# A change to a kernel

A Trainium2 kernel in raw Bass. Each change is traced through the code before it is run; then its result is given, and at the end why.

## The inputs

From the reference program:

~~~python
D_MODEL = 1024
BATCH = 1
SEQ = 256
DEPTH = 2
GRID_W = 64
CTX_LEN = 256
N_HEADS = 16
QK_NOPE = 64
QK_ROPE = 32
ROPE_FREQS = QK_ROPE // 4
V_HEAD = 64
Q_LORA = 256
KV_LORA = 128
ROPE_THETA = 10000.0
ATTN_DIM = N_HEADS * V_HEAD
SM_SCALE = (QK_NOPE + QK_ROPE) ** -0.5
Q_BLOCK = 128
F_GROUPS = 4
F_GROUP_DIM = 128
FOURIER_DIM = F_GROUPS * F_GROUP_DIM
OFF_KV = Q_LORA
OFF_KR = OFF_KV + KV_LORA
OFF_F = OFF_KR + QK_ROPE
OFF_G = OFF_F + FOURIER_DIM
IN_COLS = OFF_G + 2 * D_MODEL
D_FF = 2816
N_EXPERTS = 8
TOP_K = 2
D_FF_EXPERT = 3584
N_DENSE = (DEPTH + 1) // 2
N_MOE = DEPTH // 2
ALPHA = (2 * DEPTH) ** 0.25
BETA = (8 * DEPTH) ** -0.25
LN_EPS = 1e-6
RMS_EPS = 1e-6
kernel_name = "hybrid_mla_fnet_moe_diffusion_block"
_drawn_inputs = setup_inputs
def setup_inputs(seed: int = 0) -> dict:
    key = jax.random.key(seed)
    ks = jax.random.split(key, 32)
    def nrm(k, shape, scale):
        return jax.random.normal(k, shape, jnp.float32) * scale
    D = D_MODEL
    return {
        "x": nrm(ks[0], (BATCH, SEQ, D), 1.0),
        "c": nrm(ks[1], (BATCH, D), 1.0),
        "ctx": nrm(ks[2], (BATCH, CTX_LEN, D), 1.0),
        "c_ctx": nrm(ks[3], (D,), 1.0),
        "w_mod": nrm(ks[4], (DEPTH, D, 6 * D), 0.5 * D ** -0.5),
        "b_mod": nrm(ks[5], (DEPTH, 6 * D), 0.02),
        "w_in": nrm(ks[6], (DEPTH, D, IN_COLS), D ** -0.5),
        "g_q": 1.0 + nrm(ks[7], (DEPTH, Q_LORA), 0.02),
        "w_uq": nrm(ks[8], (DEPTH, Q_LORA, N_HEADS * (QK_NOPE + QK_ROPE)), Q_LORA ** -0.5),
        "g_kv": 1.0 + nrm(ks[9], (DEPTH, KV_LORA), 0.02),
        "w_uk": nrm(ks[10], (DEPTH, KV_LORA, N_HEADS * QK_NOPE), KV_LORA ** -0.5),
        "w_uv": nrm(ks[11], (DEPTH, KV_LORA, N_HEADS * V_HEAD), BETA * KV_LORA ** -0.5),
        "w_ao": nrm(ks[12], (DEPTH, ATTN_DIM, D), ATTN_DIM ** -0.5),
        "w_fo": nrm(ks[13], (DEPTH, FOURIER_DIM, D), BETA * FOURIER_DIM ** -0.5),
        "w_out": nrm(ks[14], (DEPTH, D, D), BETA * D ** -0.5),
        "ln1_g": 1.0 + nrm(ks[15], (DEPTH, D), 0.02),
        "ln1_b": nrm(ks[16], (DEPTH, D), 0.02),
        "ln2_g": 1.0 + nrm(ks[17], (DEPTH, D), 0.02),
        "ln2_b": nrm(ks[18], (DEPTH, D), 0.02),
        "w_ff_gate": nrm(ks[19], (N_DENSE, D, D_FF), D ** -0.5),
        "w_ff_up": nrm(ks[20], (N_DENSE, D, D_FF), BETA * D ** -0.5),
        "w_ff_down": nrm(ks[21], (N_DENSE, D_FF, D), BETA * D_FF ** -0.5),
        "w_router": nrm(ks[22], (N_MOE, D, N_EXPERTS), D ** -0.5),
        "b_router": nrm(ks[23], (N_MOE, N_EXPERTS), 0.01),
        "w_e_gate": nrm(ks[24], (N_MOE, N_EXPERTS, D, D_FF_EXPERT), D ** -0.5),
        "w_e_up": nrm(ks[25], (N_MOE, N_EXPERTS, D, D_FF_EXPERT), BETA * D ** -0.5),
        "w_e_down": nrm(ks[26], (N_MOE, N_EXPERTS, D_FF_EXPERT, D), BETA * D_FF_EXPERT ** -0.5),
    }
def setup_inputs(seed=0):
    import zlib
    import numpy as np
    out = dict(_drawn_inputs(seed))
    spreads = {}
    factors = {'ctx': 8.0,
     'c_ctx': 8.0,
     'b_mod': 8.0,
     'g_q': 8.0,
     'w_uq': 8.0,
     'g_kv': 8.0,
     'w_uk': 8.0,
     'w_uv': 6.343,
     'w_ao': 6.248,
     'b_router': 57.254}
    for name, (base, spread) in spreads.items():
        noise = np.random.default_rng([zlib.crc32(name.encode()), seed]).standard_normal(out[name].shape)
        drawn = base * np.exp(spread * noise) if base else spread * noise
        out[name] = __import__('jax').numpy.asarray(drawn.astype(out[name].dtype))
    for name, factor in factors.items():
        out[name] = (out[name] * factor).astype(out[name].dtype)
    return out
~~~

## The kernel

This version passes the check below. Parts that the changes do not touch are left out, as marked.

~~~python
from contextlib import ExitStack
import numpy as np
import concourse.bass as bass
from concourse import mybir
ALU = mybir.AluOpType
ACT = mybir.ActivationFunctionType
AX = mybir.AxisListType
F32 = mybir.dt.float32
F32R = mybir.dt.float32r
I32 = mybir.dt.int32
U32 = mybir.dt.uint32
P = 128
D = 1024
KD = D // P
SEQ = 256
CTX = 256
NTOK = SEQ + CTX
TT = NTOK // P
DEPTH = 2
HEADS = 16
NOPE = 64
ROPE = 32
QK = NOPE + ROPE
VH = 64
Q_LORA = 256
KV_LORA = 128
FG = 4
FC = 128
OFF_KV = Q_LORA
# ... lines 30 to 35 stand in the diff
D_FE = 3584
SM_SCALE = float(QK) ** -0.5
ALPHA = float((2 * DEPTH) ** 0.25)
EPS = 1e-6
# ... lines 40 to 46 stand in the diff
E_SLOTS = SLOTS + 2
assert JOB_CHUNKS % E_SLOTS == 0 and JOB_CHUNKS % HIS == 0
# ... lines 49 to 94 left out
CHUNK_OF = {c: n for n, c in enumerate(JOB_ORDER)}
assert len(JOB_ORDER) == JOB_CHUNKS
def block_order(kinds):
    seen = {c: 0 for c in LIGHT}
# ... lines 99 to 106 left out
    after = [[] for _ in range(JOB_CHUNKS)]
# ... lines 108 to 152 left out
    for step in plan:
# ... lines 154 to 157 left out
        elif step[0] in ("lgate", "lup", "ldown"):
# ... lines 159 to 166 left out
RING_AT = {two: {c: n for n, c in enumerate(CHUNKS[two])} for two in PLANS}
# ... lines 168 to 171 left out
RING = {True: 9, MID: 9, False: 7}
assert all(BODY[two] % RING[two] == 0 for two in PLANS) and BODY[False] == 2 * JOB_CHUNKS
TURNS = {two: 16 * BODY[two] // RING[two] for two in PLANS}
def ring_chunks(w):
# ... lines 176 to 184 left out
    for l in range(DEPTH):
# ... lines 186 to 192 left out
        for g in range(4):
            uq = w["w_uq"][l].rearrange("(k p) n -> p k n", p=P)[:, :, g * 4 * QK:(g + 1) * 4 * QK]
            uk = w["w_uk"][l][:, g * 4 * NOPE:(g + 1) * 4 * NOPE]
            uv = w["w_uv"][l][:, g * 4 * VH:(g + 1) * 4 * VH]
# ... lines 197 to 213 left out
        if l == 0:
# ... lines 215 to 220 left out
            for half in (1, 0):
                for fg, n, cols in DOWN_CHUNKS:
                    c0 = cols[0] * 512
                    chunks.append((("fd", half, fg, cols[0]),
                                   [(0, (n, 512 * len(cols)), down[:, fg:fg + n, c0:c0 + 512 * len(cols)])]))
    return chunks
DOWN = [(0, FT % 4)] + [(f, 4) for f in range(FT % 4, FT, 4)]
assert FT % 4 == 2
DOWN_CHUNKS = [(0, 2, (0, 1))] + [(fg, 4, (dh,)) for fg, _ in DOWN[1:] for dh in range(2)]
DOWN_GROUP = [(g, i == 0 or c[0] != DOWN_CHUNKS[i - 1][0], i + 1 == len(DOWN_CHUNKS) or DOWN_CHUNKS[i + 1][0] != c[0])
              for h in range(2) for i, c in enumerate(DOWN_CHUNKS)
              for g in (h * len(DOWN) + [f for f, _ in DOWN].index(c[0]),)]
# ... lines 233 to 236 left out
MERGE = [(kind, jj) for kind in ("ga", "gf", "ao", "fo") for jj in range(4)]
GATE_BLOCKS = (4, 5, 10, 11)
EARLY_MOD = (0, 2, 1, 3)
FOURIER_MOD = {1: 4, 4: 5}
MERGE_MOD = ({2: 6, 4: 7, 6: 8, 8: 9, 10: 10, 12: 11}, {})
# ... lines 242 to 247 stand in the diff
    streams = (0, 1) if l == 0 else (1,)
    tiles, units = [], []
# ... lines 250 to 272 left out
        g, at = divmod(i, per_group)
# ... lines 274 to 279 left out
def build(nc, w, out):
    ctx = ExitStack()
    with ctx:
        def sem(name):
            return ctx.enter_context(nc.semaphore(name))
# ... lines 285 to 290 left out
        w_hi = ctx.enter_context(nc.sbuf_tensor("w_hi", [P, HIS, SLOT], F32R))
# ... lines 292 to 296 left out
        reg_q = ctx.enter_context(nc.sbuf_tensor("reg_q", [P, 12288], F32))
# ... lines 298 to 304 left out
        lat_kv = ctx.enter_context(nc.sbuf_tensor("lat_kv", [P, NTOK], F32))
        at_lat = nc.sbuf_base - 4 * NTOK
        lat_q = ctx.enter_context(nc.sbuf_tensor("lat_q", [P, 2, NTOK], F32))
# ... lines 308 to 325 left out
        psum = ctx.enter_context(nc.psum_tensor("psum", [P, 8, 512], F32))
# ... lines 327 to 333 left out
        one = const[:, C_ONE:C_ONE + 1]
# ... lines 335 to 343 left out
        rms = reg_q[:, 8192 + 3 * NTOK:8192 + 5 * NTOK].rearrange("p (m n) -> p m n", m=2)
# ... lines 345 to 361 left out
        def over(name, shape, offset):
            return nc.alloc_sbuf_tensor_at(name, shape, F32R, offset=offset)
        w_lo = over("w_lo", [P, E_SLOTS, SLOT], at_ring)
# ... lines 365 to 379 left out
        m_hi = over("m_hi", [P, KD, NTOK], at_q + 4 * 4096)
        m_lo = over("m_lo", [P, KD, NTOK], at_ht)
        xg_hi = over("xg_hi", [P, KD, P], at_a)
        xg_lo = over("xg_lo", [P, KD, P], at_a + 4 * KD * P)
        assert at_r == at_p + 4 * 1536
        at_lo = over("at_lo", [P, 2, 4, P], at_p + 4 * 1024)
        at_hi = over("at_hi", [P, 2, 4, P], at_p + 4 * 2048)
        y_hi = over("y_hi", [P, D], at_f)
        y_lo = over("y_lo", [P, D], at_f + 4 * D)
        sel_slot = over("sel_slot", [P, 2, P], at_lat)
        sel_few = over("sel_few", [P, 2, P], at_lat + 4 * 2 * P)
        xg_next = gate1[:, :, :].rearrange("p a n -> p (a n)")[:, 0:KD * HEAVY].rearrange("p (k n) -> p k n", k=KD)
        ln_last = (lat_q[:, :, :].rearrange("p a n -> p (a n)"), reg_p[:, 0:2, :].rearrange("p a n -> p (a n)"))
        more = (at_const + 4 * C_DFTC, at_x, at_v)
        assert C_DFTC + SLOT <= C_SEL
        e_more = [nc.alloc_sbuf_tensor_at(f"e_more{i}", [P, SLOT], F32, offset=o) for i, o in enumerate(more)]
        lo_more = [over(f"w_lo_more{i}", [P, SLOT], o) for i, o in enumerate(more)]
# ... lines 397 to 402 stand in the diff
        xn_2 = nc.alloc_sbuf_tensor_at("xn_2", [P, 2, D], F32, offset=at_lat)
        xn_of = [xn, reg_q[:, 10240:12288].rearrange("p (b n) -> p b n", b=2), xn_2, xn]
        at = [0]
# ... lines 406 to 414 left out
        yc_lo = over("yc_lo", [P, D], at_gate2)
        y_c = part(D)
        yc_hi = over("yc_hi", [P, D], at_q + 4 * at[0])
# ... lines 418 to 422 left out
        at[0] = 8192
# ... lines 424 to 463 left out
        over = rpart(5)
# ... lines 465 to 481 left out
        def slot_at(at, top=NSLOT - 1):
# ... lines 483 to 507 left out
        slot_free = sem("slot_free")
        hi_ok = sem("hi_ok")
        lo_dve, lo_pool = sem("lo_dve"), sem("lo_pool")
        w_used = sem("w_used")
# ... lines 512 to 516 left out
        route_in = bmod_in
        out_done = sem("out_done")
# ... lines 519 to 524 stand in the diff
        dve_own = sem("dve_own")
        act_own = sem("act_own")
# ... lines 527 to 533 left out
        rms_mm, rms_act, lat_done = sem("rms_mm"), sem("rms_act"), sem("lat_done")
        kr_perm, kr_sum = sem("kr_perm"), sem("kr_sum")
        kr_done, kr_copied = sem("kr_done"), sem("kr_copied")
        f1_mm, f1_act, f2_mm, f2_dve = sem("f1_mm"), sem("f1_act"), sem("f2_mm"), sem("f2_dve")
        fill_mm, fill_act, fill_dve = sem("fill_mm"), sem("fill_act"), sem("fill_dve")
# ... lines 539 to 575 left out
        index_of = {name: n for n, (name, _) in enumerate(chunks)}
# ... lines 577 to 581 left out
        is_split = [name[0] in SPLIT or name[:2] == ("in", 0) for name, _ in chunks]
        splits_before = [sum(is_split[:n]) for n in range(n_static + 1)]
        n_split = splits_before[n_static]
# ... lines 585 to 590 stand in the diff
            return v.rearrange("p (k n) -> p k n", k=shape[0]) if len(shape) == 2 else v
        q0 = [0, CTX]
        t0 = [0, 2]
        nq = [NTOK, SEQ]
        plans = [merged_plan(l) for l in range(DEPTH)]
# ... lines 596 to 625 left out
        def _(sp):
# ... lines 627 to 635 left out
            def load(n):
                last = n - SLOTS
                if last >= 0 and is_split[last]:
                    sp.wait_ge(w_used, splits_before[last] + 1)
                elif last >= 0:
                    sp.wait_ge(slot_free, last - splits_before[last] + 1)
                for c0, shape, src in chunks[n][1]:
                    sp.dma_start(slot_view(n, c0, shape), src).then_inc(landed[n % SLOTS], 16)
# ... lines 644 to 658 left out
            def pair_body(two, g, wides, twos, total):
# ... lines 660 to 662 left out
                for n, (c, i) in enumerate(CHUNKS[two]):
                    slot = n % RING[two]
                    if n >= RING[two]:
                        sp.wait_ge(w_used, base + (n_split + FREED_AT[two][CHUNKS[two][n - RING[two]]] + 1))
                    else:
                        left = min(BODY[k] - FREED_AT[k][CHUNKS[k][n - RING[k]]] - 1 for k in PLANS)
                        sp.wait_ge(w_used, base + (n_split - left))
# ... lines 670 to 672 left out
                    sp.dma_start(e_slot[slot], src[c][0, i]).then_inc(landed[slot], 16)
# ... lines 674 to 679 left out
            sp.wait_ge(slot_free, n_static - n_split)
            sp.wait_ge(w_used, n_split)
# ... lines 682 to 695 left out
        def _(pe):
            pending = []
            def mm(o, lhs, rhs, start, stop, sig=None, free=None, **kw):
                ins = pe.matmul(o, lhs, rhs, start=start, stop=stop, **kw)
                if free is not None:
                    pending.append(free)
                if sig is not None:
                    ins.then_inc(sig, 1)
                elif pending:
                    ins.then_inc(pending.pop(0), 1)
                return ins
            def mm3(o, lhs, rhs, start, stop, sig=None, free=None, **kw):
                mm(o, lhs[0], rhs[0], start, False, **kw)
                mm(o, lhs[0], rhs[1], False, False, **kw)
# ... lines 710 to 717 stand in the diff
                pe.wait_ge(lo_pool, q + 1)
                return parts(q, index_of[name] % SLOTS, shape)
            def arrived(name):
                n = index_of[name]
                pe.wait_ge(landed[n % SLOTS], arrive[n])
                return n
            def mod_block(b, bank=4):
# ... lines 725 to 728 left out
                for h in range(2):
                    v = slot_view(arrived(("mod", l, cb, h)), 0, (4, 512))
# ... lines 731 to 779 left out
            def project_latents():
                pe.wait_ge(ht_act, tiles_before[2] + 2)
                pe.wait_ge(ht_dve, tiles_before[2] + 2)
                for i in range(6):
# ... lines 784 to 787 left out
                    for k in range(KD):
                        last = k == KD - 1
                        mm(psum[:, 4 + i % 2, CTX:NTOK], v[:, k, c0:c0 + P], h_t[:, k, CTX:NTOK],
                           start=(k == 0), stop=last, sig=in_mm if last else None,
                           free=slot_free if last and i % 2 else None)
# ... lines 793 to 877 left out
                second(1, 2)
                second(1, 3)
# ... lines 880 to 893 stand in the diff
                        pe.wait_ge(fill_act, 28 * l + act_fills(*before))
                        if dve_fills(*before):
# ... lines 896 to 920 stand in the diff
                    pe.wait_ge(fill_dve, 20 * l + dve_fills(g, 7))
                    pe.wait_ge((kr_done, kr_copied)[g % 2], l + 1)
# ... lines 923 to 926 left out
                    mm(psum[:, 2 + c % 2, 0:nk], q_t[0:QK, g % 2, h, at_q:at_q + P], k_t[0:QK, g % 2, h, 0:nk],
# ... lines 928 to 963 left out
            def merge(l):
# ... lines 965 to 969 left out
                for u, (kind, jj) in enumerate(MERGE):
# ... lines 971 to 976 left out
                    for i in range(2):
# ... lines 978 to 982 left out
                        for k in range(kn):
# ... lines 984 to 993 left out
                            mm3(psum[:, n % 4, a:NTOK], [y[:, k, i * P:(i + 1) * P] for y in v], x,
                                start=(k == 0), stop=last, sig=g_mm if last else None,
                                free=w_used if last and i == 1 else None)
# ... lines 997 to 1020 left out
            def dense_mixer():
                first = [(0, 0), (0, 1), (1, 0)]
                def gate_up(fp, m, cols, end, between=None):
                    v = split_chunk((("fg", "fu")[m], fp), (KD, 256))
                    for i in range(2):
                        if fp >= 1 and (fp, m) not in first:
                            pe.wait_ge(fa_done, 2 * fp - 1 + i)
                        for k in range(KD):
                            last = k == KD - 1
                            mm3(psum[:, (4 if (fp, m) == (1, 0) else 2 * m) + i, cols],
                                [x[:, k, i * P:(i + 1) * P] for x in v], (h_hi[:, k, cols], h_lo[:, k, cols]),
                                start=(k == 0), stop=last, sig=(fg_mm, fu_mm)[m] if last and end else None,
                                free=w_used if last and i == 1 and end else None)
# ... lines 1034 to 1056 left out
                for hx, half in enumerate((1, 0)):
                    for i, (fg, n) in enumerate(DOWN):
# ... lines 1059 to 1063 left out
                        for dh in range(2):
# ... lines 1065 to 1070 left out
                            for f, t in order:
                                end = fg + f == FT - 1
                                cols = slice(t * P, (t + 1) * P)
                                mm3(psum[:, ff_bank(2 * half + t, dh), :],
                                    (a_hi[:, g % 2, f, cols], a_lo[:, g % 2, f, cols]), [x[:, f, w0:w0 + 512] for x in v],
                                    start=(fg + f == 0), stop=end, sig=fd_mm if end else None,
                                    free=w_used if (f, t) == order[-1] and (i or dh) else None)
# ... lines 1078 to 1108 left out
            def pair_body(two, g, twos, total):
# ... lines 1110 to 1112 left out
                def arrived_at(c, i):
                    n = ring[(c, i)]
                    slot = n % RING[two]
                    pe.wait_ge(landed[slot], turns + (per_slot[slot] + 16 * (n // RING[two] + 1)))
# ... lines 1117 to 1119 left out
                def second(t):
                    kind, fc, h = JOB_ORDER[t]
                    slot = arrived_at("e", t)
# ... lines 1123 to 1211 left out
                def light(c, kind, b):
# ... lines 1213 to 1215 left out
                    for h in range(2):
                        slot = arrived_at(c, CHUNK_OF[(kind, b, h)])
# ... lines 1218 to 1402 left out
        def _(act):
# ... lines 1404 to 1408 left out
            def mod_copy(b, bank=4):
# ... lines 1410 to 1413 left out
                act.activation(mod_pm[:, n % 2, :], psum[:, bank, :], ACT.Copy).then_inc(mod_copied, 1)
# ... lines 1415 to 1418 left out
            def split_hi(q):
                n = split_list[q]
                act.wait_ge(landed[n % SLOTS], arrive[n])
                if q >= HIS:
                    act.wait_ge(w_used, q - HIS + 1)
                size = sum(int(np.prod(shape)) for _, shape, _ in chunks[n][1])
                act.activation(w_hi[:, q % HIS, 0:size], ring[:, n % SLOTS, 0:size], ACT.Copy).then_inc(hi_ok, 1)
# ... lines 1426 to 1489 left out
            def first_hi(j):
                act.wait_ge(ht_act, j + 1)
                act.wait_ge(ht_dve, j + 1)
                act.activation(i_hi[:, 2 * j:2 * j + 2, :], h_t[:, 2 * j:2 * j + 2, :], ACT.Copy).then_inc(ihi_ok, 1)
# ... lines 1494 to 1498 left out
            split_hi(0)
# ... lines 1500 to 1502 left out
            split_hi(1)
            split_hi(2)
            def latent(l, i, bank):
                if i < 2:
                    dst, gcol, c0 = lat_q[:, i, q0[l]:NTOK], S_GQ + 2 * l + i, q0[l]
                else:
# ... lines 1509 to 1514 stand in the diff
                act.activation(rms[:, i, c0:NTOK], psum[:, 4 + i, c0:NTOK], ACT.Sqrt, bias=eps, scale=1.0 / n)\
                   .then_inc(rms_act, 1)
            def fourier_copy(l, n):
# ... lines 1518 to 1520 left out
                act.activation(dft_1[:, n % 2, :, :], psum[:, n % 2, :], ACT.Copy).then_inc(f1_act, 1)
            for l in range(DEPTH):
                a = q0[l]
                if l == 0:
                    for i in range(3):
                        act.wait_ge(in_mm, i + 1)
                        latent(0, i, i)
                        if i == 1:
                            split_hi(3)
                    root(0, 0)
                    root(0, 1)
                    for n in range(2 * FG):
# ... lines 1533 to 1538 stand in the diff
                    for i in range(6):
                        act.wait_ge(in_mm, 8 + i + 1)
                        if i < 2:
                            latent(1, i, 4 + i)
                        else:
                            act.activation(u_t[:, i - 2, CTX:NTOK], psum[:, 4 + i % 2, CTX:NTOK], ACT.Copy)\
# ... lines 1545 to 1547 left out
                    fourier_copy(1, 0)
                    fourier_copy(1, 1)
# ... lines 1550 to 1560 stand in the diff
                    n = 8 * g + i
                    if i == 4:
                        return
                    act.wait_ge(fill_mm, 32 * l + n + 1)
# ... lines 1565 to 1567 left out
                    if i == 0:
                        if g >= 1:
                            act.wait_ge(fill_dve, 20 * l + dve_fills(g - 1, 4))
                        else:
                            act.wait_ge(kr_done, l + 1)
                            act.wait_ge(kr_copied, l + 1)
                        act.activation(q_rope[:, a:NTOK], psum[:, b, a:NTOK], ACT.Copy).then_inc(fill_act, 1)
                    elif i in (1, 2):
                        h = 2 * (i - 1)
                        act.activation(q_t[0:NOPE, g % 2, h, a:NTOK], psum[0:NOPE, b, a:NTOK], ACT.Copy)\
                           .then_inc(fill_act, 1)
                    elif i in (3, 5):
                        h = 0 if i == 3 else 2
                        act.activation(k_t[0:NOPE, g % 2, h, :], psum[0:NOPE, b, :], ACT.Copy).then_inc(fill_act, 1)
# ... lines 1582 to 1593 left out
                def turned(c):
# ... lines 1595 to 1598 left out
                        act.wait_ge(pv_mm, 16 * l + u - 1)
                    act.activation(p_t[:, u % 2, h, 0:nt, qt * P:(qt + 1) * P],
# ... lines 1601 to 1606 stand in the diff
                        fill(step[1], step[2])
                    elif step[0] == "score":
# ... lines 1609 to 1614 stand in the diff
                        mod_copy((l, step[1]), 0)
                def merged_hi(jj):
                    act.wait_ge(m_done, 8 * l + 2 * jj + 2)
                    act.activation(m_hi[:, 2 * jj:2 * jj + 2, a:NTOK], merged[:, 2 * jj:2 * jj + 2, a:NTOK], ACT.Copy)\
                       .then_inc(mhi_ok, 1)
                act.wait_ge(s_mm, 64 * l + len(tiles))
                for k in range(0, KD, 2):
                    act.activation(g_hi[:, k:k + 2, a:NTOK], h_t[:, k:k + 2, a:NTOK], ACT.Copy).then_inc(ghi_ok, 1)
                act.wait_ge(pv_out, 16 * l + len(att))
                q_out = q_m + len(MERGE)
                for u, (kind, jj) in enumerate(MERGE):
# ... lines 1626 to 1632 left out
                    if u < len(O_PARTS):
                        k0, k1 = O_PARTS[u]
                        act.activation(o_hi[u][:, :, a:NTOK], attn_t[:, k0:k1, a:NTOK], ACT.Copy).then_inc(ohi_ok, 1)
                    if u == 8:
                        act.wait_ge(g_mm, 32 * l + 16)
                        act.activation(f_hi[:, :, a:NTOK], four_t[:, :, a:NTOK], ACT.Copy).then_inc(fhi_ok, 1)
# ... lines 1639 to 1654 left out
                else:
# ... lines 1656 to 1670 left out
                    for t in range(2):
# ... lines 1672 to 1678 left out
                        act.activation(h_hi[:, :, t * P:(t + 1) * P],
                                       h_ctx[:, t, :].rearrange("p (k n) -> p k n", k=KD), ACT.Copy).then_inc(ht_act, 1)
                if l == 0:
# ... lines 1682 to 1694 left out
                    def down_hi(g):
                        fg, n = DOWN[g % len(DOWN)]
                        c0 = SEQ if g < len(DOWN) else 0
                        if g >= 2:
                            act.wait_ge(w_used, q_down + DOWN_DONE[g - 2])
                        act.wait_ge(fa_done, fg + n)
                        act.activation(a_hi[:, g % 2, 0:n, :], a_t[:, fg:fg + n, c0:c0 + SEQ], ACT.Copy).then_inc(as_hi, 1)
# ... lines 1702 to 1722 left out
            act.activation(x_res[:, 2:4, :], x_res[:, 2:4, :], ACT.Copy, scale=ALPHA).then_inc(x_scaled, 1)
# ... lines 1724 to 1738 left out
            def keep(two, i):
                act.wait_ge(xm_ok, i * 2 + 2)
                act.activation(xg_hi[:, 0:4, :], xg_next[:, 0:4, 0:P], ACT.Copy).then_inc(xg_act, 1)
                if two:
                    act.wait_ge(xd_ok, i * 3 + 2)
                    act.activation(x2, xg_next[:, :, P:HEAVY], ACT.Copy).then_inc(x2_ok, 1)
            def outputs_hi(i):
                act.wait_ge(yc_ok, 3 * i + 3)
                act.wait_ge(w_ok, i + 1)
                act.activation(yc_hi[:, :], y_c, ACT.Copy, scale=w_slot[:, 1:2]).then_inc(yc_hi_ok, 1)
                for dh in range(2):
                    act.wait_ge(y_gated, 2 * i + (dh + 1))
                    act.activation(y_hi[:, dh * 512:(dh + 1) * 512], psum[:, 4 + dh, :], ACT.Copy).then_inc(yhi_ok, 1)
            def pair_body(two, g):
                base, turns = in_body(act, two, g, twos)
                j42, j7 = g * JOB_CHUNKS, g * NFC
                def split_hi_of(t):
                    n = RING_AT[two][("e", t)]
                    slot = n % RING[two]
                    act.wait_ge(landed[slot], turns + (per_slot[slot] + 16 * (n // RING[two] + 1)))
                    act.wait_ge(hi_used, j42 + (t + 2))
                    act.activation(w_hi[:, (n_split + t) % HIS, :], e_slot[slot], ACT.Copy).then_inc(hi_ok, 1)
                split_hi_of(0)
                for step in PLANS[two]:
# ... lines 1763 to 1768 left out
                    elif op == "sig":
                        fc = step[1]
                        act.wait_ge(w_used, used(two, base, "e", "gate", fc))
# ... lines 1772 to 1792 left out
                    elif op == "lup":
                        _, c, b = step
                        wide = 4 * FEW[two][c]
                        act.wait_ge(w_used, used(two, base, c, "up", b))
# ... lines 1797 to 1806 left out
                    elif op == "taken":
                        act.wait_ge(w_used, used(two, base, "e", "up", NFC - 1))
# ... lines 1809 to 1826 left out
        def _(dve):
# ... lines 1828 to 1848 left out
            def normalise(n, src, dst, sig):
# ... lines 1850 to 1853 left out
                link(dve.reciprocal(ln_rstd[:, n % 4:n % 4 + 1], ln_std[:, n % 4:n % 4 + 1]))
                dve.tensor_scalar(dst, src, ln_mv[:, n % 4, 0:1], ln_rstd[:, n % 4:n % 4 + 1],
# ... lines 1856 to 1861 stand in the diff
                size = sum(int(np.prod(shape)) for _, shape, _ in chunks[n][1])
                m = size * 3 // 4
                low(w_lo[:, n % SLOTS, 0:m], ring[:, n % SLOTS, 0:m], w_hi[:, q % HIS, 0:m]).then_inc(lo_dve, 1)
            def modulate(l, which, t, n):
                dve.wait_ge(xn_turned[1], n + 1)
                s, m = t // 2, 2 * (which - 1)
                if (l, which) == (0, 2):
                    cols = slice(t * P, (t + 1) * P)
                    dve.wait_ge(ht_act, n + 1)
                    low(h_lo[:, :, cols], h_mod[:, :, :].rearrange("p a (k n) -> p (a k) n", k=4), h_hi[:, :, cols])\
# ... lines 1872 to 1958 left out
            def first_lo(j):
                dve.wait_ge(ihi_ok, j + 1)
                low(i_lo[:, 2 * j:2 * j + 2, :], h_t[:, 2 * j:2 * j + 2, :], i_hi[:, 2 * j:2 * j + 2, :]).then_inc(ilo_ok, 1)
# ... lines 1962 to 1967 left out
            split_lo(0)
            first_lo(2)
            first_lo(3)
            split_lo(1)
            split_lo(2)
            split_lo(3)
            for l in range(DEPTH):
                a = q0[l]
                if l == 0:
# ... lines 1977 to 1980 left out
                        dve.tensor_copy(u_t[:, i, a:NTOK], psum[:, i, a:NTOK]).then_inc(in_dve, 1)
                    dve.wait_ge(rms_act, 2)
# ... lines 1983 to 1989 stand in the diff
                    dve.wait_ge(fd_mm, 8)
                    norm_a(2, 0, 2, n)
# ... lines 1992 to 1998 left out
                    modulate(1, 1, 1, tiles_before[2] + 3)
# ... lines 2000 to 2011 stand in the diff
                dve.tensor_tensor(k_rope[64:96, :], rope_a[64:96, :], rope_b[64:96, :], ALU.add).then_inc(kr_sum, 1)
                dve.wait_ge(kr_sum, l + 1)
# ... lines 2014 to 2023 stand in the diff
                    if i not in (1, 2, 3, 4, 5):
                        return
                    dve.wait_ge(fill_mm, 32 * l + 8 * g + i + 1)
# ... lines 2027 to 2029 left out
                    if i in (1, 2):
                        dve.tensor_copy(q_t[0:NOPE, g % 2, 2 * (i - 1) + 1, a:NTOK], psum[64:128, b, a:NTOK])\
                           .then_inc(fill_dve, 1)
                    elif i in (3, 5):
                        dve.tensor_copy(k_t[0:NOPE, g % 2, 1 if i == 3 else 3, :], psum[64:128, b, :])\
# ... lines 2035 to 2057 left out
                for step in plan:
                    if step[0] == "fill":
                        fill(step[1], step[2])
                    elif step[0] == "score":
# ... lines 2062 to 2067 stand in the diff
                        values(step[1])
                    elif step[0] == "mod_sum":
                        mod_take((l, step[1]), (1,))
                def merged_lo(jj):
                    dve.wait_ge(mhi_ok, 4 * l + jj + 1)
                    low(m_lo[:, 2 * jj:2 * jj + 2, a:NTOK], merged[:, 2 * jj:2 * jj + 2, a:NTOK],
                        m_hi[:, 2 * jj:2 * jj + 2, a:NTOK]).then_inc(mlo_ok, 1)
                for k in range(0, KD, 2):
                    dve.wait_ge(ghi_ok, 4 * l + k // 2 + 1)
                    low(g_lo[:, k:k + 2, a:NTOK], h_t[:, k:k + 2, a:NTOK], g_hi[:, k:k + 2, a:NTOK])\
                        .then_inc(glo_ok, 1)
                q_out = q_m + len(MERGE)
                for u, (kind, jj) in enumerate(MERGE):
# ... lines 2081 to 2094 left out
                    if u == 8:
                        dve.wait_ge(fhi_ok, l + 1)
                        low(f_lo[:, :, a:NTOK], four_t[:, :, a:NTOK], f_hi[:, :, a:NTOK]).then_inc(flo_ok, 1)
# ... lines 2098 to 2150 left out
                if l == 0:
# ... lines 2152 to 2167 left out
                    def down_lo(g):
                        fg, n = DOWN[g % len(DOWN)]
                        c0 = SEQ if g < len(DOWN) else 0
                        dve.wait_ge(as_hi, g + 1)
                        low(a_lo[:, g % 2, 0:n, :], a_t[:, fg:fg + n, c0:c0 + SEQ], a_hi[:, g % 2, 0:n, :]).then_inc(as_lo, 1)
# ... lines 2173 to 2290 left out
            def keep(i):
                half = [slice(0, 4), slice(4, 8)]
                dve.wait_ge(xg_act, i + 1)
                low(xg_lo[:, half[0], :], xg_next[:, half[0], 0:P], xg_hi[:, half[0], :]).then_inc(xg_lo0, 1)
# ... lines 2295 to 2297 left out
                low(xg_lo[:, half[1], :], xg_next[:, half[1], 0:P], xg_hi[:, half[1], :]).then_inc(xg_dve, 1)
# ... lines 2299 to 2302 left out
            def outputs_lo(base, i):
# ... lines 2304 to 2307 left out
                dve.wait_ge(w_used, base + n_split)
# ... lines 2309 to 2312 left out
                for dh in range(2):
                    dve.wait_ge(yhi_ok, 2 * i + (dh + 1))
                    cols = slice(dh * 512, (dh + 1) * 512)
                    low(y_lo[:, cols], psum[:, 4 + dh, :], y_hi[:, cols]).then_inc(y_dve, 1)
            def pair_body(two, g):
                base, _ = in_body(dve, two, g, twos)
                j42, j7 = g * JOB_CHUNKS, g * NFC
                def split_lo_of(t):
                    slot = RING_AT[two][("e", t)] % RING[two]
# ... lines 2322 to 2350 left out
                for step in PLANS[two]:
# ... lines 2352 to 2395 left out
                    elif op == "act":
                        fc = step[1]
                        dve.wait_ge(e_tmp_ok, j7 + (fc + 1))
                        dve.wait_ge(w_used, used(two, base, "e", "up", fc))
# ... lines 2400 to 2416 left out
                    elif op == "ldown":
# ... lines 2418 to 2421 left out
                        dve.wait_ge(w_used, used(two, base, c, "down", b))
# ... lines 2423 to 2434 left out
                    elif op == "taken":
                        dve.wait_ge(w_used, used(two, base, "e", "up", NFC - 1))
# ... lines 2437 to 2476 left out
        def _(pool):
            def split_lo(q):
                n = split_list[q]
                pool.wait_ge(hi_ok, q + 1)
                size = sum(int(np.prod(shape)) for _, shape, _ in chunks[n][1])
                a = size * 3 // 4
                pool.tensor_tensor(w_lo[:, n % SLOTS, a:size], ring[:, n % SLOTS, a:size],
                                   w_hi[:, q % HIS, a:size].bitcast(F32), ALU.subtract).then_inc(lo_pool, 1)
            for q in range(4):
                split_lo(q)
            for l in range(DEPTH):
                a = q0[l]
                pool.wait_ge(kr_sum, l + 1)
# ... lines 2490 to 2495 stand in the diff
                    if step[0] == "fill" and step[2] == 4:
                        g = step[1]
# ... lines 2498 to 2502 left out
                    elif step[0] == "norm":
                        c = step[1]
                        nk = CTX if tiles[c][4] == 0 else NTOK
# ... lines 2506 to 2511 stand in the diff
                    if kind == "fo":
# ... lines 2513 to 2516 left out
                    split_lo(q_m + u + HIS)
                split_lo(q_m + len(MERGE) + 3)
                if l == 0:
                    for q in range(q_m + len(MERGE) + 4, q_end):
                        split_lo(q)
            twos, ones, total = job_counts(pool)
            def lows(two, g):
                for t in range(JOB_CHUNKS):
                    slot = RING_AT[two][("e", t)] % RING[two]
# ... lines 2526 to 2535 left out
def constants():
# ... lines 2537 to 2544 left out
    both = np.stack([np.cos(ang), -np.sin(ang)], 1) / np.sqrt(SEQ)
# ... lines 2546 to 2570 left out
def small_inputs(c, c_ctx, g_q, g_kv, w_router, b_mod):
    both = np.stack([c_ctx, c[0]], -1).reshape(KD, P, 2).transpose(1, 0, 2).reshape(P, -1)
# ... lines 2573 to 2609 left out
~~~

## The check

Each version is built for the chip and then run in the instruction-level simulator with its race detector on. The run must end, and the outputs must be finite and agree with the reference within bounds. A version can fail by a data race, a semaphore race, a deadlock, NaN or inf, wrong values, a read of memory that it has not written, or a refusal by the build. The simulator fills memory that was never written with NaN and refuses most reads of bytes that still belong to an earlier tile.

## Change 1, to the kernel above

~~~diff
--- before.py
+++ after.py
@@ -30,6 +30,7 @@
 OFF_KR = OFF_KV + KV_LORA
 OFF_F = OFF_KR + ROPE
 OFF_G = OFF_F + FG * FC
+HEADS_SIZE = 8 * QK + 4 * NOPE + 4 * VH
 D_FF = 2816
 FT = D_FF // P
 NE = 8
@@ -40,7 +41,7 @@
 SLOTS = 4
 SLOT = 2048
 HIS = 3
-SPLIT = ("ga", "gf", "ao", "fo", "out", "fg", "fu", "fd")
+SPLIT = ("heads", "ga", "gf", "ao", "fo", "out", "fg", "fu", "fd")
 LO_DVE = SLOT * 3 // 4
 NFC = D_FE // 512
 JOB_CHUNKS = 6 * NFC
@@ -242,6 +243,7 @@
 DENSE_MOD = {(fp, 1): fp - 2 for fp in range(2, 10)}
 ATT_MOD = ({}, {24: 8, 26: 9})
 LAST_MOD = {10: (0, (2, 3)), 11: (1, (4, 5))}
+HEADS_AT = ((2, 18), (2, 10))
 HI_LEFT = ((12, 8, 4), (8, 6, 4))
 LO_LEFT = ((9, 5, 1), (5, 3, 1))
 def merged_plan(l):
@@ -397,6 +399,7 @@
         e_slot = [e_ring[:, i, :] for i in range(E_SLOTS)] + [v[:, :] for v in e_more]
         lo_slot = [w_lo[:, i, :] for i in range(E_SLOTS)] + [v[:, :] for v in lo_more]
         h_mod = lat_q
+        lat_lo = over("lat_lo", [P, 3, NTOK], at_lat)
         h_ctx = reg_q[:, 8192:10240].rearrange("p (t n) -> p t n", t=2)
         z_of = [None, reg_q[:, 8192:10240].rearrange("p (b n) -> p b n", b=2),
                 reg_f[:, :].rearrange("p (b n) -> p b n", b=2), z_sb, z_sb]
@@ -519,6 +522,7 @@
         c_sig = sem("c_sig")
         c_ready = sem("c_ready")
         mod_acc = sem("mod_acc")
+        lat_ok, lhi_ok = sem("lat_ok"), sem("lhi_ok")
         mod_copied = sem("mod_copied")
         mod_sum = sem("mod_sum")
         mod_done = sem("mod_done")
@@ -585,6 +589,9 @@
         split_list = [n for n in range(n_static) if is_split[n]]
         q_ffn = splits_before[index_of[("fg", 0)]]
         q_end = splits_before[index_of[("in", 1, 0)]]
+        q_heads = [splits_before[index_of[("heads", l, 0)]] for l in range(DEPTH)]
+        def lat_hi(l, i):
+            return w_hi[:, (q_heads[l] + i) % HIS, HEADS_SIZE:HEADS_SIZE + NTOK]
         def slot_view(n, c0, shape):
             size = int(np.prod(shape))
             v = ring[:, n % SLOTS, c0:c0 + size]
@@ -710,8 +717,8 @@
                 mm(o, lhs[1], rhs[0], False, stop, sig=sig, free=free, **kw)
             def parts(q, slot, shape):
                 size = int(np.prod(shape))
-                return [v[:, i, 0:size].rearrange("p (k n) -> p k n", k=shape[0])
-                        for v, i in ((w_hi, q % HIS), (w_lo, slot))]
+                flat = [v[:, i, 0:size] for v, i in ((w_hi, q % HIS), (w_lo, slot))]
+                return flat if len(shape) == 1 else [v.rearrange("p (k n) -> p k n", k=shape[0]) for v in flat]
             def split_chunk(name, shape):
                 q = splits_before[index_of[name]]
                 pe.wait_ge(lo_dve, q + 1)
@@ -880,14 +887,16 @@
             def attention(l):
                 plan, tiles, units = plans[l]
                 a = q0[l]
-                pe.wait_ge(lat_done, l + 1)
+                pe.wait_ge(lat_done, 2 * l + 1)
                 pe.wait_ge(f2_dve, 8 * l + FG * (2 if l == 0 else 1))
+                def latent(i, c0, c1):
+                    return lat_hi(l, i)[:, c0:c1], lat_lo[:, 1 + i if i < 2 else 0, c0:c1]
                 def fill(g, i):
                     n = 8 * g + i
-                    v = arrived(("heads", l, g))
-                    uq = slot_view(v, 0, (2, 4 * QK))
-                    uk = slot_view(v, 768, (256,))
-                    uv = slot_view(v, 1024, (256,))
+                    both = split_chunk(("heads", l, g), (HEADS_SIZE,))
+                    uq = [x[:, 0:768].rearrange("p (k n) -> p k n", k=2) for x in both]
+                    uk = [x[:, 768:1024] for x in both]
+                    uv = [x[:, 1024:HEADS_SIZE] for x in both]
                     b = i % 2
                     if n >= 2:
                         before = (g, i - 2) if i >= 2 else (g - 1, i + 6)
@@ -896,25 +905,27 @@
                             pe.wait_ge(fill_dve, 20 * l + dve_fills(*before))
                     if i == 0:
                         for k in range(2):
-                            mm(psum[:, b, a:NTOK], uq[:, k, 0:4 * ROPE], lat_q[:, k, a:NTOK], start=(k == 0),
-                               stop=(k == 1), sig=fill_mm if k == 1 else None)
+                            mm3(psum[:, b, a:NTOK], [x[:, k, 0:4 * ROPE] for x in uq], latent(k, a, NTOK),
+                                start=(k == 0), stop=(k == 1), sig=fill_mm if k == 1 else None)
                     elif i in (1, 2):
                         c0 = 4 * ROPE + (i - 1) * P
                         for k in range(2):
-                            mm(psum[:, b, a:NTOK], uq[:, k, c0:c0 + P], lat_q[:, k, a:NTOK],
-                               start=(k == 0), stop=(k == 1), sig=fill_mm if k == 1 else None)
+                            mm3(psum[:, b, a:NTOK], [x[:, k, c0:c0 + P] for x in uq], latent(k, a, NTOK),
+                                start=(k == 0), stop=(k == 1), sig=fill_mm if k == 1 else None)
                     elif i in (3, 5):
                         c0 = 0 if i == 3 else P
-                        mm(psum[:, b, :], uk[:, c0:c0 + P], lat_kv[:, :], start=True, stop=True, sig=fill_mm)
+                        pe.wait_ge(lat_done, 2 * l + 2)
+                        mm3(psum[:, b, :], [x[:, c0:c0 + P] for x in uk], latent(2, 0, NTOK), start=True, stop=True,
+                            sig=fill_mm)
                     elif i == 4:
                         pe.wait_ge(fill_act, 28 * l + act_fills(g, 0))
                         mm(psum[:, b, a:NTOK], perm, q_rope[:, a:NTOK], start=True, stop=True, sig=fill_mm)
                     else:
                         for kt in range(2):
                             t = 2 * (i - 6) + kt
-                            mm(psum[:, b, kt * 256:(kt + 1) * 256], lat_kv[:, t * P:(t + 1) * P], uv,
-                               start=True, stop=True, sig=fill_mm if kt == 1 else None,
-                               free=slot_free if i == 7 and kt == 1 else None)
+                            mm3(psum[:, b, kt * 256:(kt + 1) * 256], latent(2, t * P, (t + 1) * P), uv,
+                                start=True, stop=True, sig=fill_mm if kt == 1 else None,
+                                free=w_used if i == 7 and kt == 1 else None)
                 def score(c):
                     u, g, h, _, s, qt = tiles[c]
                     pe.wait_ge(fill_act, 28 * l + act_fills(g, 7))
@@ -1509,6 +1520,15 @@
                     dst, gcol, c0 = lat_kv[:, :], S_GKV + l, 0
                 act.activation(dst, psum[:, bank, c0:NTOK], ACT.Copy, scale=small[:, gcol:gcol + 1])
                 act.activation(squares[:, i, c0:NTOK], psum[:, bank, c0:NTOK], ACT.Square).then_inc(in_act, 1)
+            def latent_hi(l, i):
+                act.wait_ge(lat_ok, 2 * l + i + 1)
+                act.wait_ge(w_used, q_heads[l])
+                if i == 0:
+                    for k in range(2):
+                        ins = act.activation(lat_hi(l, k)[:, q0[l]:NTOK], lat_q[:, k, q0[l]:NTOK], ACT.Copy)
+                else:
+                    ins = act.activation(lat_hi(l, 2), lat_kv[:, :], ACT.Copy)
+                ins.then_inc(lhi_ok, 1)
             def root(l, i):
                 c0, n = ((q0[l], Q_LORA), (0, KV_LORA))[i]
                 act.wait_ge(rms_mm, 2 * l + i + 1)
@@ -1533,6 +1553,10 @@
                         if n - 1 in FOURIER_MOD:
                             mod_copy((0, FOURIER_MOD[n - 1]))
                         fourier_copy(0, n)
+                        if n in (2, 3):
+                            latent_hi(0, n - 2)
+                        if n >= 2 * FG - 2:
+                            split_hi(q_heads[0] + n - (2 * FG - 2))
                 else:
                     n = stats_before[2] + 4
                     std(n)
@@ -1550,11 +1574,15 @@
                     modulate(1, 1, 0, tiles_before[2] + 2)
                     modulate(1, 1, 1, tiles_before[2] + 3)
                     root(1, 0)
+                    split_hi(q_heads[1])
+                    latent_hi(1, 0)
                     act.wait_ge(in_mm, 8 + 7)
                     latent(1, 2, 0)
                     root(1, 1)
                     fourier_copy(1, 2)
+                    latent_hi(1, 1)
                     fourier_copy(1, 3)
+                    split_hi(q_heads[1] + 1)
                 plan, tiles, att = plans[l]
                 q_m = splits_before[index_of[("ga", l, 0)]]
                 def fill(g, i):
@@ -1601,6 +1629,7 @@
                                    psum[:, 4 + c % 2, 0:nt * P].rearrange("p (k n) -> p k n", k=nt), ACT.Copy)\
                        .then_inc(t_out, 1)
                     if len(tiles) - c in HI_LEFT[l]:
+                        act.wait_ge(w_used, q_m)
                         split_hi(q_m + HI_LEFT[l].index(len(tiles) - c))
                 for step in plan:
                     if step[0] == "fill":
@@ -1609,6 +1638,8 @@
                         if step[1] >= 3:
                             turned(step[1] - 3)
                         exp(step[1])
+                        if step[1] in HEADS_AT[l]:
+                            split_hi(q_heads[l] + 2 + HEADS_AT[l].index(step[1]))
                     elif step[0] == "turn" and step[1] + 3 >= len(tiles):
                         turned(step[1])
                     elif step[0] == "mod":
@@ -1856,6 +1887,14 @@
                                   ALU.subtract, ALU.mult).then_inc(sig, 1)
             def low(dst, src, hi):
                 return dve.tensor_tensor(dst, src, hi.bitcast(F32), ALU.subtract)
+            def latent_lo(l, i):
+                dve.wait_ge(lhi_ok, 2 * l + i + 1)
+                if i == 0:
+                    for k in range(2):
+                        ins = low(lat_lo[:, 1 + k, q0[l]:NTOK], lat_q[:, k, q0[l]:NTOK], lat_hi(l, k)[:, q0[l]:NTOK])
+                else:
+                    ins = low(lat_lo[:, 0, :], lat_kv[:, :], lat_hi(l, 2))
+                ins.then_inc(lat_done, 1)
             def split_lo(q):
                 n = split_list[q]
                 dve.wait_ge(hi_ok, q + 1)
@@ -1983,7 +2022,8 @@
                     dve.reciprocal(rms[:, 0, a:NTOK], rms[:, 0, a:NTOK])
                     link(dve.reciprocal(rms[:, 1, :], rms[:, 1, :]))
                     for k in range(2):
-                        dve.tensor_tensor(lat_q[:, k, a:NTOK], lat_q[:, k, a:NTOK], rms[:, 0, a:NTOK], ALU.mult)
+                        ins = dve.tensor_tensor(lat_q[:, k, a:NTOK], lat_q[:, k, a:NTOK], rms[:, 0, a:NTOK], ALU.mult)
+                    ins.then_inc(lat_ok, 1)
                 else:
                     n = stats_before[2] + 4
                     add_dense(0)
@@ -2000,12 +2040,15 @@
                     dve.wait_ge(rms_act, 3)
                     link(dve.reciprocal(rms[:, 0, a:NTOK], rms[:, 0, a:NTOK]))
                     for k in range(2):
-                        dve.tensor_tensor(lat_q[:, k, a:NTOK], lat_q[:, k, a:NTOK], rms[:, 0, a:NTOK], ALU.mult)
+                        ins = dve.tensor_tensor(lat_q[:, k, a:NTOK], lat_q[:, k, a:NTOK], rms[:, 0, a:NTOK], ALU.mult)
+                    ins.then_inc(lat_ok, 1)
+                    split_lo(q_heads[1])
+                    latent_lo(1, 0)
                     dve.wait_ge(in_mm, 8 + 8)
                     dve.tensor_copy(k_rope[64:96, :], psum[64:96, 1, :]).then_inc(in_dve, 1)
                     dve.wait_ge(rms_act, 4)
                     link(dve.reciprocal(rms[:, 1, :], rms[:, 1, :]))
-                dve.tensor_tensor(lat_kv[:, :], lat_kv[:, :], rms[:, 1, :], ALU.mult).then_inc(lat_done, 1)
+                dve.tensor_tensor(lat_kv[:, :], lat_kv[:, :], rms[:, 1, :], ALU.mult).then_inc(lat_ok, 1)
                 dve.wait_ge(kr_perm, l + 1)
                 dve.tensor_tensor(rope_a[64:96, :], k_rope[64:96, :], cos[64:96, :], ALU.mult)
                 link(dve.tensor_tensor(rope_b[64:96, :], psum[64:96, 6, :], sin[64:96, :], ALU.mult))
@@ -2014,10 +2057,18 @@
                 for h in range(4):
                     ins = dve.tensor_copy(k_t[64:96, 0, h, :], k_rope[64:96, :])
                 ins.then_inc(kr_done, 1)
+                if l == 1:
+                    latent_lo(1, 1)
                 for n in range(2 * FG) if l == 0 else (2, 3):
                     if l == 0 and n - 2 in FOURIER_MOD:
                         mod_take((0, FOURIER_MOD[n - 2]))
                     fourier_out(l, n)
+                    if l == 0 and n in (2, 3):
+                        latent_lo(0, n - 2)
+                    if l == 0 and n >= 2 * FG - 2:
+                        split_lo(q_heads[0] + n - (2 * FG - 2))
+                    if l == 1 and n == 3:
+                        split_lo(q_heads[1] + 1)
                 plan, tiles, att = plans[l]
                 q_m = splits_before[index_of[("ga", l, 0)]]
                 def fill(g, i):
@@ -2062,6 +2113,8 @@
                         top_score(step[1])
                     elif step[0] == "norm":
                         inverse(step[1])
+                        if step[1] - 1 in HEADS_AT[l]:
+                            split_lo(q_heads[l] + 2 + HEADS_AT[l].index(step[1] - 1))
                         if len(tiles) - step[1] in LO_LEFT[l]:
                             split_lo(q_m + LO_LEFT[l].index(len(tiles) - step[1]))
                     elif step[0] == "take":
@@ -2490,6 +2543,9 @@
                 for h in range(4):
                     ins = pool.tensor_copy(k_t[64:96, 1, h, :], k_rope[64:96, :])
                 ins.then_inc(kr_copied, 1)
+                pool.wait_ge(kr_copied, l + 1)
+                for q in range(q_heads[l], q_heads[l] + 2):
+                    split_lo(q)
                 plan, tiles, att = plans[l]
                 q_m = splits_before[index_of[("ga", l, 0)]]
                 for step in plan:
@@ -2506,6 +2562,8 @@
                         pool.wait_ge(s_rec, 64 * l + c + 1)
                         pool.tensor_scalar(p_buf[c % 4][:, 0:nk], p_buf[c % 4][:, 0:nk], s_inv[:, c % 4:c % 4 + 1],
                                            1.0, ALU.mult, ALU.mult).then_inc(s_nrm, 1)
+                        if c - 1 in HEADS_AT[l]:
+                            split_lo(q_heads[l] + 2 + HEADS_AT[l].index(c - 1))
                         if len(tiles) - c in LO_LEFT[l]:
                             split_lo(q_m + LO_LEFT[l].index(len(tiles) - c))
                 for u, (kind, jj) in enumerate(MERGE):
~~~

### Trace

1. Hunks in order.
- `HEADS_SIZE` = 768 + 256 + 256 = 1280.
- `"heads"` joins `SPLIT`: eight more split chunks, so `n_split`, `q_m` and `q_end` move.
- `HEADS_AT = ((2, 18), (2, 10))`.
- `lat_lo`: F32R `[P, 3, NTOK]` at `at_lat`.
- New semaphores `lat_ok`, `lhi_ok`.
- `q_heads`; `lat_hi` = `w_hi` columns 1280:1792, slot `(q_heads[l] + i) % 3`.
- `parts` accepts a flat shape.
- PE `attention`: `lat_done` waits `2l+1` and `2l+2`; fills become `mm3` in banks 0/1; the chunk is freed on `w_used`.
- ACT: `latent_hi`, four `split_hi` per layer, and `wait_ge(w_used, q_m)`.
- DVE: `latent_lo`, `lat_ok` increments, four `split_lo` per layer.
- Pool: a `kr_copied` wait, four `split_lo` per layer.

2. Layout. `at_lat = nc.sbuf_base - 4 * NTOK` follows the `lat_kv` allocation and `lat_q` comes next. Plane 0 of `lat_lo` is therefore `lat_kv` and planes 1, 2 are `lat_q[:, 0]`, `lat_q[:, 1]`. `latent_lo` writes `lat_lo[:, 1 + k]` from `lat_q[:, k]` and `lat_lo[:, 0]` from `lat_kv`: an exact in-place overlap. PE's index `1 + i if i < 2 else 0` agrees. 1792 ≤ 2048, and a heads `split_hi` writes only 0:1280, so it leaves `lat_hi` alone. No SBUF is added.

3. Operands. ACT copies F32 to F32R in SBUF, DVE and Pool subtract in SBUF, and Pool touches no PSUM. DVE covers 0:960 and Pool 960:1280. Matmul outputs are 512 or 256 fp32 columns, within one bank; stationary slices are 128 columns. The Trainium skill gives 256 semaphores per core. The kernel's total is in lines left out.

4. Are `lat_hi` and `lat_lo` written before they are read? Layer 0: the second `lat_q` multiply raises `lat_ok` to 1, and ACT copies both planes and raises `lhi_ok` to 1. DVE subtracts and raises `lat_done` to 1, which PE waits for. The `lat_kv` multiply gives 2, 2, 2, met at `fill(0, 3)`; fills 6 and 7 come later in PE's stream. Layer 1 uses values 3 and 4, with waits `2l+i+1`, `2l+1`, `2l+2`. The q planes are written on 256:512 and read on `a:NTOK` = 256:512. The Trainium skill (PSUM — Partial Sum Buffer) states that the ScalarE and VectorE queues are strict FIFO; the increment sits on the last engine instruction of each pair. Each semaphore has a single incrementing engine, so no wait can be met in two ways.

5. Does the in-place subtraction destroy a value that ACT still needs? `dve.wait_ge(lhi_ok, 2 * l + i + 1)` stands first, and the same chain places it after DVE's own multiply. No printed line reads `lat_q` or `lat_kv` as full values during attention any more.

6. Does `latent_hi` overwrite live weights? All three `w_hi` slots are touched. `act.wait_ge(w_used, q_heads[l])` requires every earlier split chunk to be freed. Layer 0 has `split_hi(0..3)` before it, so the value is 4. PE used those chunks only after `lo_dve` and `lo_pool`, so the DVE and Pool reads of `w_hi` are finished too.

7. Do the merge weights overwrite `lat_hi` early? `split_hi(q_m)` alone waits for `w_used >= q_m - 2`, that is heads chunks 0 and 1, while groups 2 and 3 still read `lat_hi`. The added `act.wait_ge(w_used, q_m)` demands all four: in layer 0, chunks 4..7 are heads and `q_m` = 8. The `free` is queued on the final matmul of `fill(g, 7)` and lands on a later matmul. MATMULs complete in program order, so every `lat_hi` read is done.

8. Can that wait hang? Layer 0 has 64 tiles (`64 * l`), so the wait comes at c = 52, and group 3 starts at 48. Layer 1 has half the queries, 32 tiles, so c = 24, the first tile of group 3. `score` waits for `act_fills(g, 7)`, so `fill(3, 7)` has run. The increment itself sits in `pending` until the next `mm` without `sig`. `turned(24)` follows `score` step 27, and `ATT_MOD` places mod blocks at 24 and 26. The plan and the value matmuls are left out; the printed lines show no cycle.

9. Counting order of `hi_ok`, `lo_dve`, `lo_pool`. Layer 0: 0..3, then 4 and 5 at Fourier n = 6, 7 (Pool after `kr_copied`), 6 at score 2 / norm 3, 7 at score 18 / norm 19, then `q_m` = 8 onward. Layer 1: `q_heads[1]`, +1, +2 at 2/3, +3 at 10/11, then `q_m`. The sequence is the same on all three engines, so `q + 1` names the right chunk.

10. `w_hi` slot reuse among heads. `split_hi(6)` waits `w_used >= 4`, already met. `split_hi(7)` shares slot 1 with chunk 4 and waits `w_used >= 5`, given after `fill(0, 7)`, long before score 18. Chunk 7 is needed by `fill(3, 0)`, before score 48; in layer 1 the split at 10/11 precedes group 3 at 24. A hang would need `fill(3, 0)` ahead of step 19 (or 11). The `g % 2` buffers of `q_t` and `k_t` keep group 3's fills behind group 1's scores, which run to 31 (or 15).

11. ACT/DVE cross waits before attention. Layer 0: ACT's `latent_hi(0, 0)` at n = 2 needs `lat_ok` 1, which DVE gives before its Fourier loop. DVE's `latent_lo(0, 0)` after `fourier_out(0, 2)` needs only ACT's step n = 2. Layer 1: ACT runs `root(1, 0)`, `split_hi`, `latent_hi(1, 0)`; DVE runs multiply, `split_lo`, `latent_lo(1, 0)`, a matching order. `latent_hi(1, 1)` needs `lat_ok` 4, which follows `rms_act` 4 from the earlier `root(1, 1)`. DVE's `latent_lo(1, 1)` precedes `fourier_out(1, 2)` and needs `fourier_copy(1, 2)`, whose waits are left out. The early `split_hi(q_heads[1])` needs chunk n − 4 freed; the chunk list is also left out.

12. Ring loads. `load` picks `w_used` or `slot_free` from `is_split[last]`, and PE now frees heads chunks on `w_used`. The closing waits use `n_static - n_split` and `n_split`, both derived. The counts agree.

13. Accumulation. `mm3` sets `start` on its first matmul only. Fills 0–2 start at k = 0 and add five more matmuls. In fills 6 and 7, kt = 1 starts a new group in the same bank. The Trainium skill (PSUM — Partial Sum Buffer) says this clears the bits and not the data. Group kt = 0 has issued all three matmuls by then, so its columns 0:256 stay intact.

14. Values. The products are hi·hi, hi·lo and lo·hi; only lo·lo is dropped. The factors on `g_q`, `w_uq`, `g_kv` and `w_uk` multiply the scores by 4096, so the softmax is sharp and projection error matters. The Trainium skill does not say how many bits float32r keeps. A two-part split leaves a second-order term only.

15. Weighing. No printed line gives a certain fault. The residual risks are the semaphore total, a cycle through the unprinted plan, and tolerance under the sharp softmax. The riskiest new access is the merge `split_hi` writing over `lat_hi`, closed by `act.wait_ge(w_used, q_m)`. The version is expected to pass.

Verdict before the run: it passes the check (chance of passing: 69 in 100).

### Result

The version passed the check. It also gave the right result on a Trainium2 chip.

## Why change 1 passed

A near version failed with a data race:

~~~text
RaceCondition: Serialization hazard (Pool instruction with Q7 core 0 reading SBUF partitions 64-79 then Pool instruction with Q7 core 4 reading SBUF partitions 64-79): the earlier instruction is Pool instruction #13 and engine Pool is only synchronized with Pool instructions through #9 when the current instruction issues; two Q7 cores both reading, or both writing, the same 16 SBUF partitions at the same time can corrupt data and hang the Pool engine (seen on trn2 hardware). Make the Pool engine wait for the earlier instruction's completion before it issues the current one.
Earlier instruction:
[cut]
~~~

From that version to this one:

~~~diff
--- before.py
+++ after.py
@@ -2544,4 +2544,5 @@
                     ins = pool.tensor_copy(k_t[64:96, 1, h, :], k_rope[64:96, :])
                 ins.then_inc(kr_copied, 1)
+                pool.wait_ge(kr_copied, l + 1)
                 for q in range(q_heads[l], q_heads[l] + 2):
                     split_lo(q)
~~~

The exposed place is Pool's own queue. The change puts `split_lo(q)` straight after four `pool.tensor_copy(k_t[64:96, 1, h, :], k_rope[64:96, :])`. `split_lo` waits only on `hi_ok`, which ACT raises before its own `kr_copied` wait, so only `pool.wait_ge(kr_copied, l + 1)` holds the subtraction until the last copy has completed.

The near version lacks that line. Its message names Q7 core 0 and then core 4 reading partitions 64-79: likely a copy (#13) and then the 128-partition `tensor_tensor`.

The deciding rule comes from the message: two Q7 cores may not both read, or both write, the same 16 partitions at once, whatever the tensors. The Trainium skill (GPSIMD Engine Reference) states that consecutive Pool instructions are no barrier between cores.

Before the change the copies had no such wait. Pool's printed `tensor_scalar` waits on `s_rec`, likely downstream of `act.wait_ge(kr_copied, l + 1)` through the fills and scores; Pool's fill lines are left out. The near version on a chip: not run.

The trace in hindsight. The forecast was right. Its reasons skipped the risk that the near run exposes: step 1 lists the `kr_copied` wait and step 9 says "Pool after `kr_copied`", yet no step asks what it guards. Steps 4 to 7 and 9 carried the forecast. Step 15's riskiest access, closed by `act.wait_ge(w_used, q_m)`, was not run without that wait.

Step 14 is false in part: "multiply the scores by 4096" holds for the nope term; the rope term skips `g_kv` and `w_uk` and gets 64. Step 10's last reason does not cover `fill(3, 0)`: that fill is copied to `q_rope`, which has no `g % 2` buffer, so only the left-out plan places it after step 19 (or 11).

Steps 6, 8, 10 and 11 rested on the left-out chunk list and plan. The result settles step 15's doubts: semaphore total, plan cycle, tolerance.

To carry over. When a change places a new Pool instruction right after one on a partition range that starts above 0, such as `[64:96]`, and two different Q7 cores would both read, or both write, the same 16 partitions, check that Pool waits for the earlier one's completion, directly or through another engine, even if the two share no tensor.
